# A change to a kernel

A Trainium2 kernel in Tile for eight cores. Each change is traced through the code before it is run; then its result is given, and at the end why.

## The inputs

From the reference program:

~~~python
D_MODEL = 2048
BATCH = 1
SEQ = 512
DEPTH = 1
GRID_W = 64
HEAD_DIM = 128
MIX_WIDTH = D_MODEL
NA_WIDTH = MIX_WIDTH // 2
DA_WIDTH = MIX_WIDTH - NA_WIDTH
NA_HEADS = NA_WIDTH // HEAD_DIM
DA_HEADS = DA_WIDTH // HEAD_DIM
DA_QK_DIM = HEAD_DIM // 2
NA_WIN_ROWS_MAX = 8
NA_WIN_COLS = 16
T5_BUCKETS = 32
T5_MAX_DIST = 128
D_FF = -(-8 * D_MODEL // (3 * 256)) * 256
Q_BLOCK = 128
EPS = 1e-6
PROJ_WIDTH = 3 * NA_WIDTH + 2 * DA_HEADS * 2 * DA_QK_DIM + DA_WIDTH
kernel_name = "hybrid_na_diffattn_adaln_block"
_drawn_inputs = setup_float32
def setup_float32(seed: int = 0) -> dict:
    key = jax.random.key(0)
    ks = jax.random.split(key, 20)
    f32 = jnp.float32
    D = D_MODEL
    nrm = lambda k, shape, s: jax.random.normal(k, shape, f32) * s
    return {
        "x": nrm(ks[0], (BATCH, SEQ, D), 1.0),
        "c": nrm(ks[1], (BATCH, D), 1.0),
        "w_ada": nrm(ks[2], (DEPTH, D, 6 * D), 0.5 * D ** -0.5),
        "b_ada": nrm(ks[3], (DEPTH, 6 * D), 0.01),
        "norm1_g": 1.0 + nrm(ks[4], (DEPTH, D), 0.02),
        "w_in": nrm(ks[5], (DEPTH, D, PROJ_WIDTH), D ** -0.5),
        "na_rpb": nrm(ks[6], (DEPTH, NA_HEADS, 2 * NA_WIN_ROWS_MAX - 1, 2 * NA_WIN_COLS - 1), 0.5),
        "na_out_g": 1.0 + nrm(ks[7], (DEPTH, NA_WIDTH), 0.02),
        "da_lambda": nrm(ks[8], (DEPTH, 4, DA_QK_DIM), 0.1),
        "da_subln_g": 1.0 + nrm(ks[9], (DEPTH, HEAD_DIM), 0.02),
        "t5_table": nrm(ks[10], (T5_BUCKETS, DA_HEADS), 0.5),
        "w_out": nrm(ks[11], (DEPTH, MIX_WIDTH, D), MIX_WIDTH ** -0.5),
        "norm2_g": 1.0 + nrm(ks[12], (DEPTH, D), 0.02),
        "w_gate": nrm(ks[13], (DEPTH, D, D_FF), D ** -0.5),
        "w_up": nrm(ks[14], (DEPTH, D, D_FF), D ** -0.5),
        "w_down": nrm(ks[15], (DEPTH, D_FF, D), D_FF ** -0.5),
        "final_g": 1.0 + nrm(ks[16], (D,), 0.02),
    }
def setup_float32(seed=0):
    import zlib
    import numpy as np
    out = dict(_drawn_inputs(seed))
    spreads = {}
    factors = {'b_ada': 3.978,
     'norm1_g': 8.0,
     'na_out_g': 8.0,
     'da_lambda': 5.745,
     'da_subln_g': 8.0,
     't5_table': 2.825,
     'norm2_g': 8.0,
     'final_g': 2.906}
    for name, (base, spread) in spreads.items():
        noise = np.random.default_rng([zlib.crc32(name.encode()), seed]).standard_normal(out[name].shape)
        drawn = base * np.exp(spread * noise) if base else spread * noise
        out[name] = __import__('jax').numpy.asarray(drawn.astype(out[name].dtype))
    for name, factor in factors.items():
        out[name] = (out[name] * factor).astype(out[name].dtype)
    return out
def setup_inputs():
    return {k: jnp.asarray(v).astype(jnp.bfloat16) for k, v in setup_float32(0).items()}
~~~

## The kernel

This version passes the check below. Parts that the changes do not touch are left out, as marked.

~~~python
import concourse.bass as bass
from concourse import mybir
BF = mybir.dt.bfloat16
HF = mybir.dt.float16
F32 = mybir.dt.float32
AF = mybir.ActivationFunctionType
OP = mybir.AluOpType
AX = mybir.AxisListType
EPS = 1e-6
NEG = -1.0e30
ALL = ("core_a", "core_b", "hbm")
T5_STARTS = [(-511, 15), (-90, 14), (-63, 13), (-45, 12), (-31, 11), (-22, 10), (-15, 9), (-11, 8),
# ... lines 13 to 15 left out
def input_shard_spec():
    return {
# ... lines 18 to 24 left out
        "w_down": (None, None, ALL),
        "final_g": (ALL,),
    }
def kernel(tc, ins, outs):
    nc = tc.nc
    V, S, G, T, Y = nc.vector, nc.scalar, nc.gpsimd, nc.tensor, nc.sync
    cores = [list(range(8))]
# ... lines 32 to 37 stand in the diff
    queue = []
    def load(dst, src, depth=4, after=None):
        i = Y.dma_start(out=dst, in_=src)
        if len(queue) >= depth:
            dep(i, queue[-depth])
        if after is not None:
# ... lines 44 to 50 stand in the diff
          PEo):
        NB = {"pj": 3, "sc": 2, "tr": 2, "mi": 1}
        def bank(shape, dt, name, tag="mi"):
            return ps.tile(shape, dt, name=name, tag=tag, bufs=NB[tag])
        MA = sb.tile([128, 8, 2], F32, name="MA")
        MB = sb.tile([128, 8, 2], F32, name="MB")
        M2 = sb.tile([128, 8, 4], F32, name="M2")
        ODA = sb.tile([128, 8, 512], BF, name="ODA", tag="r6", bufs=2)
        ONA = sb.tile([128, 8, 512], BF, name="ONA", tag="r6", bufs=2)
# ... lines 60 to 67 stand in the diff
            o = apos[0]
# ... lines 69 to 77 stand in the diff
                n = dst.shape[1]
                e = nhalf[:] if n == 1 else nhalf[:].to_broadcast([128, n])
                G.tensor_tensor(out=dst, in0=src, in1=e, op=OP.pow)
            def rsqrt_eps(dst, src, scale=1.0):
                V.tensor_scalar(out=dst, in0=src, scalar1=scale, scalar2=EPS, op0=OP.mult, op1=OP.add)
                pw(dst, dst)
            def gather(cc, k, dst, src, pat="R p f -> S p R f"):
                inc = cc.remote_dma_broadcast_einops(dst, src, remote_sem=cc.sems[k], repeat=pat)
                cc.wait_inc(cc.sems[k], inc, acquire=[dst])
# ... lines 87 to 92 stand in the diff
            brow2 = sb.tile([4, 256], BF, name="brow2")
            ad1 = [sb.tile([128, 16, 256], BF, name=f"ad1{s}", tag="r4", bufs=2) for s in range(2)]
            winv = ins["w_in"][0].rearrange("(k p) f -> p k f", p=128)
            SEG = [3072, 4096, 5120, 0, 1024, 2048]
            wi = sb.tile([128, 16, 6, 128], BF, name="wi", tag="r1", bufs=1)
            def load_wi(k0, k1, segs):
                for s in segs:
                    load(wi[:, k0:k1, s, :], winv[:, k0:k1, bass.ds(pid * 128 + SEG[s], 128)])
# ... lines 101 to 130 stand in the diff
            G.affine_select(out=ident[:], in_=onesb[:], pattern=[[-1, 128]], compare_op=OP.is_equal, fill=0.0,
                            base=0, channel_multiplier=1)
            id16 = sb.tile([128, 128], HF, name="id16")
            V.tensor_copy(out=id16[:], in_=ident[:])
            flip = sb.tile([128, 128], BF, name="flip")
            G.affine_select(out=flip[:], in_=onesb[:], pattern=[[1, 128]], compare_op=OP.is_equal, fill=0.0,
                            base=-127, channel_multiplier=1)
            onef = sb.tile([128, 1], F32, name="onef")
            V.memset(onef[:], 1.0)
            def spread(nm, parts, scale, n):
                sums = sb.tile([128, n], F32, name="su" + nm)
                V.tensor_reduce(out=sums[:], in_=parts, axis=AX.X, op=OP.add)
                rsqrt_eps(sums[:], sums[:], scale=scale)
                dia = sb.tile([128, n, 128], F32, name="di" + nm, tag="dia", bufs=1)
                pb_ = bank([128, n, 128], F32, "pb" + nm, "tr")
                for i in range(n):
                    V.tensor_scalar(out=dia[:, i], in0=ident[:], scalar1=sums[:, i:i + 1], scalar2=None, op0=OP.mult)
                    T.matmul(pb_[:, i], lhsT=onef[:].to_broadcast([128, 128]), rhs=dia[:, i], start=True, stop=True)
                return pb_[:].rearrange("p a b -> p (a b)")
# ... lines 150 to 158 left out
            V.tensor_scalar(out=ec[:], in0=ec[:], scalar1=1.0, scalar2=None, op0=OP.add)
            V.reciprocal(out=ec[:], in_=ec[:])
            cs = sb.tile([128, 16], HF, name="cs")
            V.tensor_tensor(out=cs[:], in0=pc[:, 0:16], in1=ec[:], op=OP.mult)
            gn1 = sb.tile([128, 16], F32, name="gn1")
            V.tensor_copy(out=gn1[:], in_=pc[:, 16:32])
            def gemv(dst, w, c0, br, bs, bh):
# ... lines 166 to 171 stand in the diff
                pm = bank([128, 2], F32, f"pm{s}")
                for h in range(2):
                    gemv(pm[:, h:h + 1], ad1[s], 128 * h, brow, s, h)
# ... lines 175 to 184 stand in the diff
                    if k % 3 == 1:
                        S.activation(xT[:, kt], xT[:, kt], AF.Identity, scale=a1[:, kt:kt + 1], bias=sh)
                    else:
                        V.tensor_scalar(out=xT[:, kt], in0=xT[:, kt], scalar1=a1[:, kt:kt + 1], scalar2=sh,
                                        op0=OP.mult, op1=OP.add)
            mod1(0)
# ... lines 191 to 256 stand in the diff
            V.tensor_reduce(out=lr[:], in_=lm[:], axis=AX.X, op=OP.add)
            le = sb.tile([128, 2], F32, name="le")
            S.activation(le[:], lr[:], AF.Exp)
            nlam = sb.tile([128, 1], F32, name="nlam")
            V.scalar_tensor_tensor(out=nlam[:], in0=le[:, 1:2], scalar=0.2, in1=le[:, 0:1], op0=OP.subtract, op1=OP.subtract)
            pqd, pkd = bank([128, 512], F32, "pqd", "pj"), bank([128, 512], F32, "pkd", "pj")
            pvd = bank([128, 4, 128], F32, "pvd", "pj")
# ... lines 264 to 282 left out
            gcol = sb.tile([128, 4], F32, name="gcol")
# ... lines 284 to 289 left out
            od = sb.tile([128, 512], BF, name="od")
# ... lines 291 to 293 left out
            def da_scores(qt):
                for m in range(2):
                    s_ = bank([128, 512], F32, f"sd{qt}{m}", "sc")
                    T.matmul(s_[:], lhsT=qd[64 * m:64 * m + 64, 128 * qt:128 * qt + 128], rhs=kd[64 * m:64 * m + 64, :],
                             start=True, stop=False)
                    T.matmul(s_[:], lhsT=flip[:], rhs=W5[:, 384 - 128 * qt:896 - 128 * qt], start=False, stop=True)
                    V.tensor_reduce(out=nmx[:, qt, m:m + 1], in_=s_[:], axis=AX.X, op=OP.max, negate=True)
                    S.activation(pbuf[m][qt % 2], s_[:], AF.Exp, bias=nmx[:, qt, m:m + 1], accum_out=sm[:, qt, m:m + 1])
            def da_mix(qt):
# ... lines 303 to 307 left out
                pt = bank([128, 4, 128], F32, f"ptd{qt}", "tr")
                first = None
                for k in range(4):
                    for m in range(2):
                        a = T.matmul(pt[:, k], lhsT=pbuf[m][qt % 2][:, 128 * k:128 * k + 128], rhs=d[:, m],
# ... lines 313 to 315 left out
                        elif m == 0:
                            dep(a, first, False)
                V.tensor_copy(out=aT[:, :, 128 * qt:128 * qt + 128], in_=pt[:])
# ... lines 319 to 336 stand in the diff
            kn_ = [0]
            def nk(n):
                for k in range(kn_[0], kn_[0] + n):
                    for p, s in ((pqn, 3), (pkn, 4), (pvn, 5)):
                        T.matmul(p[:], lhsT=wi[:, k, s], rhs=hT[:, k], start=(k == 0), stop=(k == 15))
# ... lines 342 to 365 stand in the diff
            vnT = at(512)
            S.activation(qn.rearrange("p (h r c) -> p h r c", h=8, r=8), pqn[:].rearrange("p (r h c) -> p h r c", r=8, h=8),
                         AF.Copy, scale=128.0 ** -0.5)
            V.tensor_copy(out=kn.rearrange("p (h r c) -> p h r c", h=8, r=8),
                          in_=pkn[:].rearrange("p (r h c) -> p h r c", r=8, h=8))
            S.copy(out=vnT.rearrange("p (h r c) -> p h r c", h=8, r=8), in_=pvn[:].rearrange("p (r h c) -> p h r c", r=8, h=8))
            nmn = sb.tile([128, 4], F32, name="nmn")
# ... lines 373 to 399 stand in the diff
            def na_scores(j):
                w = 128 if j == 0 else 256
                s_ = bank([128, 256], F32, f"sn{j}", "sc")
                if j == 0:
                    T.matmul(s_[0:64, 0:128], lhsT=qn[:, 0:64], rhs=kn[:, 0:128], start=True, stop=False)
                    T.matmul(s_[64:128, 0:128], lhsT=qn[:, 448:512], rhs=kn[:, 384:512], start=True, stop=False)
                    T.matmul(s_[0:64, 0:128], lhsT=flip[:, 0:64], rhs=BA, start=False, stop=True)
                    T.matmul(s_[64:128, 0:128], lhsT=flip[:, 64:128], rhs=BA, start=False, stop=True)
                else:
                    T.matmul(s_[:], lhsT=qn[:, 128 * j - 64:128 * j + 64], rhs=kn[:, 128 * j - 128:128 * j + 128],
                             start=True, stop=False)
# ... lines 411 to 432 stand in the diff
            xTo = sb.tile([128, 2, 512], BF, name="xTo")
            def mod2(i):
                a, j, bs = ((0, 0, 2), (0, 1, 4), (1, 0, 3))[i]
                for h in range(2):
                    gemv(pm2[:, 2 * i + h:2 * i + h + 1], ad2[a], 256 * j + 128 * h, brow2, bs - 2, h)
            def mod2_done():
# ... lines 439 to 445 stand in the diff
                    T.transpose(pt[:, t], xo[:, t, 128 * j:128 * j + 128], ident[:])
                V.tensor_copy(out=xTo[:, j], in_=pt[:].rearrange("p a b -> p (a b)"))
            base = sb.tile([128, 2, 512], F32, name="base", tag="k4")
            def da_base(th, j):
                pd = bank([128, 256], F32, f"pmd{th}{j}", "pj")
                for R in range(8):
                    T.matmul(pd[:], lhsT=wo[:, 8 + R, 128 * j:128 * j + 128], rhs=ODA[:, R, 256 * th:256 * th + 256],
# ... lines 453 to 501 stand in the diff
                pd = bank([128, 256], F32, f"pmn{th}{j}", "pj")
                for R in range(8):
                    T.matmul(pd[:], lhsT=wo[:, R, 128 * j:128 * j + 128], rhs=ONA[:, R, 256 * th:256 * th + 256],
                             start=(R == 0), stop=(R == 7))
                t_ = sb.tile([128, 256], F32, name=f"tm{th}{j}", tag="f1", bufs=3)
                V.scalar_tensor_tensor(out=t_[:], in0=pd[:], scalar=g1c[:, j:j + 1], in1=rn[:, 256 * th:256 * th + 256],
                                       op0=OP.mult, op1=OP.mult)
                V.tensor_tensor(out=x2p[:, th, j], in0=t_[:], in1=base[:, j, 256 * th:256 * th + 256], op=OP.add)
# ... lines 510 to 512 left out
            def x2_sums(th):
                psx = bank([128, 2], F32, f"psx{th}", "tr")
                colsum(psx, [sqx[th][:, 0], sqx[th][:, 1]], 2)
                sxc = sb.tile([128, 2], F32, name=f"sxc{th}")
                V.tensor_copy(out=sxc[:], in_=psx[:])
                gather(c1, 10 + th, S2R[:, th], sxc[:])
# ... lines 519 to 556 stand in the diff
                for k in range(16):
                    t_ = sb.tile([128, 256], BF, name=f"ht{th}{k}", tag="ht", bufs=3)
                    V.tensor_tensor(out=t_[:], in0=X2R[:, th, k // 2, k % 2], in1=r2[:], op=OP.mult)
                    if k % 2 == 0:
                        S.activation(h2[:, k, 256 * th:256 * th + 256], t_[:], AF.Identity,
                                     scale=M2[:, k // 2, k % 2:k % 2 + 1], bias=M2[:, k // 2, 2 + k % 2:3 + k % 2])
                    else:
                        V.tensor_scalar(out=h2[:, k, 256 * th:256 * th + 256], in0=t_[:],
# ... lines 565 to 571 stand in the diff
                    b = T.matmul(pt[:, 1], lhsT=w[:, 704 + 128 * i:832 + 128 * i], rhs=r, start=False, stop=(k == 15),
                                 skip_group_check=True)
                    if k == 0:
                        dep(b, a, False)
                else:
                    T.matmul(pt[:, 0], lhsT=gu5[:, k], rhs=r,
                             start=(k == 0), stop=(k == 15))
            def finish_ff(cc, k, pt, th, i):
                n = 128 if i < 5 else 64
                s_ = sb.tile([128, 256], BF, name=f"sl{th}{i}", tag="sl", bufs=2)
# ... lines 582 to 586 left out
                else:
# ... lines 588 to 590 left out
                    d0, d1 = FFb[th][0:64, 9:17], FFb[th][64:128, 8:16]
                    inc = cc.remote_dma_broadcast_einops(d0, f_[0:64], remote_sem=cc.sems[k], repeat="R p f -> S p R f")
                    inc += cc.remote_dma_broadcast_einops(d1, f_[0:64], remote_sem=cc.sems[k], repeat="R p f -> S p R f")
                    cc.wait_inc(cc.sems[k], inc, acquire=[d0, d1])
            make_h2(0)
            pts = [bank([128, 2, 256], F32, f"gu0{i}", ("pj", "pj", "pj", "sc")[i]) for i in range(4)]
# ... lines 597 to 619 stand in the diff
            for t in range(4):
                th, o = t // 2, 128 * (t % 2)
                pd = bank([128, 256], F32, f"pdn{t}", "pj")
                n = 0
                for i in range(5):
                    for R in range(8):
# ... lines 626 to 645 left out
~~~

## The check

Each version is built for the chip and then run in the instruction-level simulator with its race detector on. The run must end, and the outputs must be finite and agree with the reference within bounds. A version can fail by a data race, a semaphore race, a deadlock, NaN or inf, wrong values, a read of memory that it has not written, or a refusal by the build. The simulator fills memory that was never written with NaN and refuses most reads of bytes that still belong to an earlier tile. Tile gives a tile its slot at its first write; tiles of one tag take their slots in the order in which the code first writes them, while other ready work may be reordered; a deadlock over slots is found when the kernel is built. The race detector takes semaphore waits and drains, with what follows from them, as order. Queue order serves between TensorE's matmuls and transposes, except in the row-tile case below; on another engine it does not order a compute instruction's write after an earlier compute instruction's read, whatever the distance. It also counts as data races, when nothing orders them, two engines on one PSUM bank and 32-partition quadrant, reads included; two matmuls from different row tiles of one tiling mode into one bank and quadrant; and two Pool instructions in which different Q7 cores both read or both write the same 16 partitions, the cores being counted from each operand's start partition. A wait on an engine's compute instruction covers its earlier compute instructions. Most reads of SBUF or PSUM bytes last written under another tensor's name are refused, padding included.

## Change 1, to the kernel above

~~~diff
--- before.py
+++ after.py
@@ -32,6 +32,8 @@
     pid = Y.partition_id()
     out = outs[0][0]
     def dep(a, b, sync=True):
+        if not sync:
+            return
         tc.add_manual_dep(a.ins, b.ins.name, mybir.DependencyInfo(
             mybir.DependencyClass.Sync if sync else mybir.DependencyClass.NoSync,
             mybir.DependencyReason.DATA), reason="order")
@@ -44,7 +46,7 @@
             dep(i, after)
         queue.append(i)
         return i
-    PEo = tc.manual_schedule(engines={mybir.EngineType.PE})
+    PEo = tc.manual_schedule()
     with (tc.sbuf_pool(name="sb", bufs=1) as sb,
           tc.psum_pool(name="ps", bufs=1) as ps,
           tc.tile_pool(name="dr", bufs=1, space=bass.MemoryType.DRAM) as dr,
@@ -60,8 +62,6 @@
         SNA = sb.tile([128, 8, 4], F32, name="SNA")
         X2R = sb.tile([128, 2, 8, 2, 256], BF, name="X2R", tag="r7", bufs=1)
         S2R = sb.tile([128, 2, 8, 2], F32, name="S2R")
-        FFa = [sb.tile([128, 4, 8, 256], BF, name="FFa0")]
-        FFb = [sb.tile([128, 17, 256], BF, name="FFb0")]
         arena = sb.tile([128, 12736], BF, name="arena", tag="r5", bufs=1)
         apos = [0]
         def at(n, dt=HF):
@@ -69,9 +69,8 @@
             apos[0] += n
             assert apos[0] <= 12736
             return arena[:, o:o + n].bitcast(dt)
-        with tc.collective(replica_groups=cores, sems=18, stream="one",
-                           shared_outs=[MA[:], MB[:], M2[:], ODA[:], ONA[:], SNA[:], X2R[:], S2R[:],
-                                        FFa[0][:], FFb[0][:]]) as c1:
+        with tc.collective(replica_groups=cores, sems=12, stream="one",
+                           shared_outs=[MA[:], MB[:], M2[:], ODA[:], ONA[:], SNA[:], X2R[:], S2R[:]]) as c1:
             nhalf = sb.tile([128, 1], F32, name="nhalf")
             V.memset(nhalf[:], -0.5)
             def pw(dst, src):
@@ -87,6 +86,10 @@
             cg = sb.tile([32, 128], BF, name="cg")
             S.dma_start(out=cg[0:16, :], in_=ins["c"][0].rearrange("(k p) -> k p", p=128))
             S.dma_start(out=cg[16:32, :], in_=ins["norm1_g"][0].rearrange("(k p) -> k p", p=128))
+            trow = sb.tile([1, 32], BF, name="trow")
+            S.dma_start(out=trow[:], in_=ins["t5_table"][:, :].rearrange("a b -> b a"))
+            rp = sb.tile([15, 31], BF, name="rp")
+            S.dma_start(out=rp[:], in_=ins["na_rpb"][0, 0])
             wav = ins["w_ada"][0].rearrange("(k p) f -> p k f", p=128)
             poff = pid * 256 + (pid // 4) * 1024
             brow = sb.tile([2, 256], BF, name="brow")
@@ -101,30 +104,33 @@
             def load_ad1(s):
                 for h in range(2):
                     load(ad1[s][:, 8 * h:8 * h + 8], wav[:, 8 * h:8 * h + 8, bass.ds(poff + 1024 * s, 256)])
+            xa = sb.tile([128, 4, 2048], BF, name="xa", tag="r2", bufs=2)
+            xn = sb.tile([128, 4, 2048], HF, name="xn", tag="r2", bufs=2)
+            xv = ins["x"][0].rearrange("(t p) f -> p t f", p=128)
             load_ad1(0)
             for s in range(2):
                 Y.dma_start(out=brow[s:s + 1, :], in_=ins["b_ada"][:, bass.ds(poff + 1024 * s, 256)])
-            xa = sb.tile([128, 4, 2048], BF, name="xa", tag="r2", bufs=2)
-            xn = sb.tile([128, 4, 2048], HF, name="xn", tag="r2", bufs=2)
-            xv = ins["x"][0].rearrange("(t p) f -> p t f", p=128)
             for t in range(4):
                 load(xa[:, t], xv[:, t])
             load_wi(0, 4, range(3))
             load_ad1(1)
-            trow = sb.tile([1, 32], BF, name="trow")
-            Y.dma_start(out=trow[:], in_=ins["t5_table"][:, :].rearrange("a b -> b a"))
-            rp = sb.tile([15, 31], BF, name="rp")
-            Y.dma_start(out=rp[:], in_=ins["na_rpb"][0, 0])
             load_wi(4, 8, range(3))
             load_wi(8, 12, range(3))
             load_wi(12, 16, range(3))
-            lamt = sb.tile([128, 4, 64], BF, name="lamt")
-            Y.dma_start(out=lamt[:].rearrange("p a b -> p (a b)"),
-                        in_=ins["da_lambda"][:, :, :].rearrange("o a b -> o (a b)").to_broadcast([128, 256]))
-            grow = sb.tile([4, 128], BF, name="grow")
-            Y.dma_start(out=grow[0:2], in_=ins["norm2_g"][0].rearrange("(k p) -> k p", p=128))
-            Y.dma_start(out=grow[2:3], in_=ins["na_out_g"][:, :])
-            Y.dma_start(out=grow[3:4], in_=ins["da_subln_g"][:, :])
+            for hh in range(2):
+                load_wi(8 * hh, 8 * hh + 4, range(3, 6))
+                load_wi(8 * hh + 4, 8 * hh + 8, range(3, 6))
+            for s in range(2, 6):
+                Y.dma_start(out=brow2[s - 2:s - 1, :], in_=ins["b_ada"][:, bass.ds(pid * 256 + 2048 * s, 256)])
+            xo = sb.tile([128, 4, 256], BF, name="xo", tag="xo")
+            load(xo[:], xv[:, :, bass.ds(pid * 256, 256)])
+            ad2 = [sb.tile([128, 16, 512], BF, name="ad2a", tag="ffa"), sb.tile([128, 16, 256], BF, name="ad2b", tag="ffb")]
+            def load_ad2(t, j, s):
+                for h in range(2):
+                    load(t[:, 8 * h:8 * h + 8, 256 * j:256 * j + 256], wav[:, 8 * h:8 * h + 8, bass.ds(pid * 256 + 2048 * s, 256)])
+            load_ad2(ad2[0], 0, 2)
+            load_ad2(ad2[0], 1, 4)
+            load_ad2(ad2[1], 0, 3)
             onesb = sb.tile([128, 128], BF, name="onesb")
             V.memset(onesb[:], 1.0)
             ident = sb.tile([128, 128], BF, name="ident")
@@ -166,6 +172,39 @@
                 for k in range(16):
                     T.matmul(dst, lhsT=w[:, k, c0:c0 + 128], rhs=cs[:, k:k + 1], start=(k == 0), stop=False)
                 T.matmul(dst, lhsT=br[:, 128 * bh:128 * bh + 128], rhs=ident[0:br.shape[0], bs:bs + 1], start=False, stop=True)
+            Fr = sb.tile([1, 1024], BF, name="Fr", tag="row", bufs=1)
+            for (s0, b), (s1, _) in zip(T5_STARTS[:-1], T5_STARTS[1:]):
+                V.tensor_copy(out=Fr[:, s0 + 511:s1 + 511], in_=trow[:, b:b + 1].to_broadcast([1, s1 - s0]))
+            V.memset(Fr[:, 1023:1024], 0.0)
+            PB = sb.tile([15, 48], BF, name="PB")
+            V.memset(PB[:], NEG)
+            V.tensor_copy(out=PB[:, 15:31], in_=rp[:, 7:23])
+            Fd = dr.tile([1, 1024], BF, name="Fd")
+            Pd = dr.tile([15, 48], BF, name="Pd")
+            EB = dr.tile([16, 15, 32], BF, name="EB")
+            EA = dr.tile([2, 8, 15, 16], BF, name="EA")
+            W5 = at(896, BF)
+            tB = at(256, BF).rearrange("p (a b) -> p a b", a=8)
+            tA = at(128, BF).rearrange("p (a b) -> p a b", a=8)
+            BB = at(256, BF)
+            BA = at(128, BF)
+            pda, rda, eb, ea, fda = Pd[:], ins["na_rpb"][0, 0], EB[:], EA[:], Fd[:]
+            def tables(n):
+                if n == 0:
+                    S.dma_start(out=Fd[:], in_=Fr[:])
+                    S.dma_start(out=Pd[:], in_=PB[:])
+                    for h in range(2):
+                        S.dma_start(out=EA[h], in_=bass.AP(rda.tensor, rda.offset + 8 - 8 * h, [[1, 8], [31, 15], [1, 16]]))
+                elif n == 1:
+                    S.dma_start(out=W5, in_=bass.AP(fda.tensor, fda.offset, [[1, 128], [1, 896]]))
+                    S.dma_start(out=EB[:], in_=bass.AP(pda.tensor, pda.offset, [[1, 16], [48, 15], [1, 32]]))
+                    for h in range(2):
+                        S.dma_start(out=tA[64 * h:64 * h + 64].rearrange("p a b -> p (a b)"),
+                                    in_=bass.AP(ea.tensor, ea.offset + (1 - h) * 8 * 240, [[16, 8], [240, 8], [1, 128]]))
+                else:
+                    for h in range(2):
+                        S.dma_start(out=tB[64 * h:64 * h + 64].rearrange("p a b -> p (a b)"),
+                                    in_=bass.AP(eb.tensor, eb.offset + h * 8 * 480, [[32, 8], [480, 8], [1, 256]]))
             a1 = sb.tile([128, 16], F32, name="a1")
             def mod1(s):
                 M = (MA, MB)[s]
@@ -175,10 +214,10 @@
                 mp = sb.tile([128, 2], F32, name=f"mp{s}")
                 V.tensor_copy(out=mp[:], in_=pm[:])
                 gather(c1, s, M[:], mp[:])
+            def modulate(s):
+                M = (MA, MB)[s]
                 V.scalar_tensor_tensor(out=a1[:, 8 * s:8 * s + 8], in0=M[:, 4:8, :].rearrange("p a b -> p (a b)"), scalar=1.0,
                                        in1=gn1[:, 8 * s:8 * s + 8], op0=OP.add, op1=OP.mult)
-            def modulate(s):
-                M = (MA, MB)[s]
                 for k in range(8):
                     kt = 8 * s + k
                     sh = M[:, k // 2, (k % 2):(k % 2) + 1]
@@ -191,66 +230,72 @@
             xT = sb.tile([128, 16, 512], HF, name="xT", tag="r3", bufs=1)
             ms = sb.tile([128, 4, 2], F32, name="ms")
             rx = sb.tile([128, 4], F32, name="rx")
-            for t in range(4):
-                S.activation(xn[:, t, 0:1024], xa[:, t, 0:1024], AF.Square, scale=2048.0 ** -0.5, accum_out=ms[:, t, 0:1])
-                V.tensor_tensor_reduce(out=xn[:, t, 1024:2048], in0=xa[:, t, 1024:2048], in1=xa[:, t, 1024:2048],
+            CA = 1280
+            def x_stat(t):
+                S.activation(xn[:, t, 0:CA], xa[:, t, 0:CA], AF.Square, scale=2048.0 ** -0.5, accum_out=ms[:, t, 0:1])
+                V.tensor_tensor_reduce(out=xn[:, t, CA:2048], in0=xa[:, t, CA:2048], in1=xa[:, t, CA:2048],
                                        scale=1.0 / 2048, scalar=0.0, op0=OP.mult, op1=OP.add, accum_out=ms[:, t, 1:2])
+            def x_rs(t):
                 V.tensor_scalar(out=rx[:, t:t + 1], in0=ms[:, t, 0:1], scalar1=ms[:, t, 1:2], scalar2=EPS, op0=OP.add, op1=OP.add)
                 pw(rx[:, t:t + 1], rx[:, t:t + 1])
+            def x_tr(t):
                 V.tensor_scalar(out=xn[:, t], in0=xa[:, t], scalar1=rx[:, t:t + 1], scalar2=None, op0=OP.mult)
                 for h in range(2):
-                    pt = bank([128, 8, 128], HF, f"pt{t}{h}", "tr")
+                    pt = bank([128, 8, 128], HF, f"pt{t}{h}", ("tr", "sc")[h])
                     for k in range(8):
                         T.transpose(pt[:, k], xn[:, t, (8 * h + k) * 128:(8 * h + k + 1) * 128], id16[:])
-                    if h == 0:
-                        V.tensor_copy(out=xT[:, 8 * h:8 * h + 8, 128 * t:128 * t + 128], in_=pt[:])
-                    else:
-                        S.copy(out=xT[:, 8 * h:8 * h + 8, 128 * t:128 * t + 128], in_=pt[:])
+                    xp.append(pt)
+            def x_ev(t):
+                V.tensor_copy(out=xT[:, 0:8, 128 * t:128 * t + 128], in_=xp[2 * t][:])
+                S.copy(out=xT[:, 8:16, 128 * t:128 * t + 128], in_=xp[2 * t + 1][:])
+            xp = []
+            x_stat(0)
+            x_rs(0)
+            tables(0)
+            x_stat(1)
+            x_tr(0)
+            x_rs(1)
+            x_ev(0)
+            x_stat(2)
+            x_tr(1)
+            x_rs(2)
+            tables(1)
+            x_ev(1)
+            x_stat(3)
+            x_tr(2)
+            x_rs(3)
+            x_ev(2)
+            x_tr(3)
+            x_ev(3)
             modulate(0)
             mod1(1)
+            tables(2)
+            lamt = sb.tile([128, 4, 64], BF, name="lamt")
+            S.dma_start(out=lamt[:].rearrange("p a b -> p (a b)"),
+                        in_=ins["da_lambda"][:, :, :].rearrange("o a b -> o (a b)").to_broadcast([128, 256]))
+            grow = sb.tile([4, 128], BF, name="grow")
+            S.dma_start(out=grow[0:2], in_=ins["norm2_g"][0].rearrange("(k p) -> k p", p=128))
+            S.dma_start(out=grow[2:3], in_=ins["na_out_g"][:, :])
+            S.dma_start(out=grow[3:4], in_=ins["da_subln_g"][:, :])
             modulate(1)
             hT = xT
-            Fr = sb.tile([1, 1024], BF, name="Fr", tag="row", bufs=2)
-            for (s0, b), (s1, _) in zip(T5_STARTS[:-1], T5_STARTS[1:]):
-                G.tensor_copy(out=Fr[:, s0 + 511:s1 + 511], in_=trow[:, b:b + 1].to_broadcast([1, s1 - s0]))
-            G.memset(Fr[:, 1023:1024], 0.0)
-            Fd = dr.tile([1, 1024], BF, name="Fd")
-            Y.dma_start(out=Fd[:], in_=Fr[:])
-            W5 = at(896, BF)
-            fda = Fd[:]
-            Y.dma_start(out=W5, in_=bass.AP(fda.tensor, fda.offset, [[1, 128], [1, 896]]))
-            PB = sb.tile([15, 48], BF, name="PB")
-            G.memset(PB[:], NEG)
-            G.tensor_copy(out=PB[:, 15:31], in_=rp[:, 7:23])
-            Pd = dr.tile([15, 48], BF, name="Pd")
-            Y.dma_start(out=Pd[:], in_=PB[:])
-            Rd = dr.tile([15, 31], BF, name="Rd")
-            Y.dma_start(out=Rd[:], in_=rp[:])
-            tB = at(256, BF).rearrange("p (a b) -> p a b", a=8)
-            tA = at(128, BF).rearrange("p (a b) -> p a b", a=8)
-            pda, rda = Pd[:], Rd[:]
-            EB = dr.tile([16, 15, 32], BF, name="EB")
-            EA = dr.tile([2, 8, 15, 16], BF, name="EA")
-            Y.dma_start(out=EB[:], in_=bass.AP(pda.tensor, pda.offset, [[1, 16], [48, 15], [1, 32]]))
-            for h in range(2):
-                Y.dma_start(out=EA[h], in_=bass.AP(rda.tensor, rda.offset + 8 - 8 * h, [[1, 8], [31, 15], [1, 16]]))
-            eb, ea = EB[:], EA[:]
-            for h in range(2):
-                Y.dma_start(out=tB[64 * h:64 * h + 64].rearrange("p a b -> p (a b)"),
-                            in_=bass.AP(eb.tensor, eb.offset + h * 8 * 480, [[32, 8], [480, 8], [1, 256]]))
-                Y.dma_start(out=tA[64 * h:64 * h + 64].rearrange("p a b -> p (a b)"),
-                            in_=bass.AP(ea.tensor, ea.offset + (1 - h) * 8 * 240, [[16, 8], [240, 8], [1, 128]]))
-            BB = at(256, BF)
+            wo = sb.tile([128, 16, 256], BF, name="wo", tag="r4", bufs=2)
+            wov = ins["w_out"][0].rearrange("(k p) f -> p k f", p=128)
+            for h in (1, 0):
+                load(wo[:, 8 * h:8 * h + 8], wov[:, 8 * h:8 * h + 8])
+            gu = [sb.tile([128, 5, 1408], BF, name=f"gu{q}", tag="r2", bufs=2) for q in range(2)]
+            gu.append(sb.tile([128, 6, 1408], BF, name="gu2", tag="r1", bufs=1))
+            wgv = ins["w_gate"][0].rearrange("(k p) f -> p k f", p=128)
+            wuv = ins["w_up"][0].rearrange("(k p) f -> p k f", p=128)
+            def load_gu(q, k0, n, depth):
+                k = 5 * q + k0
+                load(gu[q][:, k0:k0 + n, 0:704], wgv[:, k:k + n], depth)
+                load(gu[q][:, k0:k0 + n, 704:1408], wuv[:, k:k + n], depth)
+            for q in range(2):
+                load_gu(q, 0, 2, 4)
+                load_gu(q, 2, 3, 4)
             G.tensor_copy(out=BB.rearrange("p (h r c) -> p h r c", r=8, c=8), in_=tB.rearrange("p r (h c) -> p h r c", c=8))
-            BA = at(128, BF)
             G.tensor_copy(out=BA.rearrange("p (h r c) -> p h r c", r=8, c=8), in_=tA.rearrange("p r (h c) -> p h r c", c=8))
-            for hh in range(2):
-                load_wi(8 * hh, 8 * hh + 4, range(3, 6))
-                load_wi(8 * hh + 4, 8 * hh + 8, range(3, 6))
-            for s in range(2, 6):
-                Y.dma_start(out=brow2[s - 2:s - 1, :], in_=ins["b_ada"][:, bass.ds(pid * 256 + 2048 * s, 256)])
-            xo = sb.tile([128, 4, 256], BF, name="xo", tag="xo")
-            load(xo[:], xv[:, :, bass.ds(pid * 256, 256)])
             lm = sb.tile([128, 2, 64], F32, name="lm", tag="f1", bufs=3)
             lr = sb.tile([128, 2], F32, name="lr")
             V.tensor_tensor(out=lm[:], in0=lamt[:, 0:4:2], in1=lamt[:, 1:4:2], op=OP.mult)
@@ -319,18 +364,19 @@
             obuf = [at(128) for _ in range(2)]
             ssd = sb.tile([128, 4], F32, name="ssd")
             obs = {}
+            pos = {}
             def da_out(qt):
                 po = bank([128, 128], F32, f"po{qt}", "mi")
                 for k in range(4):
                     T.matmul(po[:], lhsT=aT[:, k, 128 * qt:128 * qt + 128], rhs=vd[:, k], start=(k == 0), stop=(k == 3))
+                S.activation(obuf[qt % 2], po[:], AF.Square, scale=128.0 ** -0.5, accum_out=ssd[:, qt:qt + 1])
+                rsqrt_eps(ssd[:, qt:qt + 1], ssd[:, qt:qt + 1])
+                pos[qt] = po
+            def da_fin(qt):
                 ob = obuf[qt % 2]
-                S.activation(ob, po[:], AF.Square, scale=128.0 ** -0.5, accum_out=ssd[:, qt:qt + 1])
-                rsqrt_eps(ssd[:, qt:qt + 1], ssd[:, qt:qt + 1])
-                V.tensor_scalar(out=ob, in0=po[:], scalar1=ssd[:, qt:qt + 1], scalar2=None, op0=OP.mult)
-                obs[qt] = ob
-            def da_fin(qt):
+                V.tensor_scalar(out=ob, in0=pos[qt][:], scalar1=ssd[:, qt:qt + 1], scalar2=None, op0=OP.mult)
                 pt = bank([128, 128], HF, f"pto{qt}", "tr")
-                T.transpose(pt[:], obs[qt], id16[:])
+                T.transpose(pt[:], ob, id16[:])
                 V.tensor_scalar(out=od[:, 128 * qt:128 * qt + 128], in0=pt[:], scalar1=g08[:, 0:1], scalar2=None, op0=OP.mult)
             pqn, pkn = bank([128, 512], F32, "pqn", "pj"), bank([128, 512], F32, "pkn", "pj")
             pvn = bank([128, 512], F32, "pvn", "pj")
@@ -342,24 +388,34 @@
                 kn_[0] += n
             nk(1)
             da_scores(0)
-            nk(3)
+            nk(2)
             da_scores(1)
             nk(2)
             da_mix(0)
             nk(1)
             da_out(0)
-            nk(1)
             da_mix(1)
             nk(1)
+            da_scores(2)
             da_fin(0)
+            nk(1)
             da_out(1)
-            da_scores(2)
-            nk(3)
+            nk(2)
             da_fin(1)
             gather(c1, 3, ODA[:, :, 0:256], od[:, 0:256])
             da_scores(3)
-            nk(4)
+            nk(1)
             da_mix(2)
+            nk(1)
+            da_out(2)
+            nk(1)
+            da_mix(3)
+            da_fin(2)
+            nk(1)
+            da_out(3)
+            nk(2)
+            da_fin(3)
+            gather(c1, 4, ODA[:, :, 256:512], od[:, 256:512])
             qn = at(512)
             kn = at(512)
             vn = at(512).rearrange("p (a b) -> p a b", a=4)
@@ -373,27 +429,19 @@
             smn = sb.tile([128, 4], F32, name="smn")
             rsn = sb.tile([128, 4], F32, name="rsn")
             pon = bank([128, 512], F32, "pon", "pj")
-            ad2 = [sb.tile([128, 16, 512], BF, name=f"ad2{s}", tag="r2", bufs=2) for s in range(2)]
-            def load_ad2(s):
-                i, j = {2: (0, 0), 4: (0, 1), 3: (1, 0), 5: (1, 1)}[s]
-                for h in range(2):
-                    load(ad2[i][:, 8 * h:8 * h + 8, 256 * j:256 * j + 256],
-                         wav[:, 8 * h:8 * h + 8, bass.ds(pid * 256 + 2048 * s, 256)])
-            for s in (2, 4, 3):
-                load_ad2(s)
-            wo = sb.tile([128, 16, 256], BF, name="wo", tag="r4", bufs=2)
-            wov = ins["w_out"][0].rearrange("(k p) f -> p k f", p=128)
-            for h in (1, 0):
-                load(wo[:, 8 * h:8 * h + 8], wov[:, 8 * h:8 * h + 8])
-            load_ad2(5)
-            gu = [sb.tile([128, 8, 1408], BF, name="gu0", tag="r1", bufs=1), sb.tile([128, 8, 1408], BF, name="gu1", tag="r5", bufs=1)]
-            wgv = ins["w_gate"][0].rearrange("(k p) f -> p k f", p=128)
-            wuv = ins["w_up"][0].rearrange("(k p) f -> p k f", p=128)
-            for k in range(0, 16, 2):
-                load(gu[k // 8][:, k % 8:k % 8 + 2, 0:704], wgv[:, k:k + 2])
-                load(gu[k // 8][:, k % 8:k % 8 + 2, 704:1408], wuv[:, k:k + 2])
+            load_gu(2, 0, 2, 3)
+            load_gu(2, 2, 2, 3)
+            load_gu(2, 4, 2, 3)
             gfb = sb.tile([128, 256], BF, name="gfb")
             Y.dma_start(out=gfb[:], in_=ins["final_g"][:].rearrange("(o f) -> o f", o=1).to_broadcast([128, 256]))
+            wd = [sb.tile([128, 11, 256], BF, name=f"wd{q}", tag=("r4" if q < 2 else "r6"), bufs=2) for q in range(4)]
+            wdv = ins["w_down"][0]
+            def load_wd(q):
+                for R in (2 * q, 2 * q + 1):
+                    z = R % 2
+                    load(wd[q][:, 5 * z:5 * z + 5], wdv[704 * R:704 * R + 640].rearrange("(i p) f -> p i f", p=128))
+                    load(wd[q][64 * z:64 * z + 64, 10], wdv[704 * R + 640:704 * R + 704])
+            load_wd(0)
             pnb = [at(256) for _ in range(4)]
             pTn = [at(256).rearrange("p (a b) -> p a b", a=2) for _ in range(4)]
             dgn = [at(128) for _ in range(4)]
@@ -411,22 +459,28 @@
                     T.matmul(s_[:], lhsT=flip[:], rhs=BB, start=False, stop=True)
                 V.tensor_reduce(out=nmn[:, j:j + 1], in_=s_[:, 0:w], axis=AX.X, op=OP.max, negate=True)
                 S.activation(pnb[j][:, 0:w], s_[:, 0:w], AF.Exp, bias=nmn[:, j:j + 1], accum_out=smn[:, j:j + 1])
-            def na_rest(j):
+            def na_mix(j):
                 w = 128 if j == 0 else 256
                 V.reciprocal(out=rsn[:, j:j + 1], in_=smn[:, j:j + 1])
                 V.tensor_scalar(out=dgn[j], in0=id16[:], scalar1=rsn[:, j:j + 1], scalar2=None, op0=OP.mult)
                 pt = bank([128, 2, 128], F32, f"ptn{j}", "tr")
                 for b in range(w // 128):
                     T.matmul(pt[:, b], lhsT=pnb[j][:, 128 * b:128 * b + 128], rhs=dgn[j], start=True, stop=True)
+                V.tensor_copy(out=pTn[j][:, 0:w // 128], in_=pt[:, 0:w // 128])
+            sqn = sb.tile([128, 512], BF, name="sqn", tag="sq", bufs=2)
+            def na_out(j):
                 pT = pTn[j]
-                V.tensor_copy(out=pT[:, 0:w // 128], in_=pt[:, 0:w // 128])
                 if j == 0:
                     T.matmul(pon[:, 0:64], lhsT=vn[:, 0], rhs=pT[:, 0, 0:64], start=True, stop=True)
                     T.matmul(pon[:, 448:512], lhsT=vn[:, 3], rhs=pT[:, 0, 64:128], start=True, stop=True)
+                    sl = [slice(0, 64), slice(448, 512)]
                 else:
                     for b in range(2):
                         T.matmul(pon[:, 128 * j - 64:128 * j + 64], lhsT=vn[:, j - 1 + b], rhs=pT[:, b],
                                  start=(b == 0), stop=(b == 1))
+                    sl = [slice(128 * j - 64, 128 * j + 64)]
+                for z in sl:
+                    S.activation(sqn[:, z], pon[:, z], AF.Square)
             pm2 = bank([128, 6], F32, "pm2", "pj")
             g1c = sb.tile([128, 2], F32, name="g1c")
             m2p = sb.tile([128, 4], F32, name="m2p")
@@ -439,7 +493,6 @@
                 V.tensor_copy(out=g1c[:], in_=pm2[:, 0:2])
                 V.scalar_tensor_tensor(out=m2p[:, 0:2], in0=pm2[:, 2:4], scalar=1.0, in1=gcol[:, 0:2], op0=OP.add, op1=OP.mult)
                 V.tensor_copy(out=m2p[:, 2:4], in_=pm2[:, 4:6])
-                gather(c1, 2, M2[:], m2p[:])
             def xown(j):
                 pt = bank([128, 4, 128], BF, f"pxo{j}", "tr")
                 for t in range(4):
@@ -453,49 +506,50 @@
                              start=(R == 0), stop=(R == 7))
                 V.scalar_tensor_tensor(out=base[:, j, 256 * th:256 * th + 256], in0=pd[:], scalar=g1c[:, j:j + 1],
                                        in1=xTo[:, j, 256 * th:256 * th + 256], op0=OP.mult, op1=OP.add)
-            xown(0)
-            xown(1)
+            mod2(0)
+            na_scores(0)
+            na_scores(1)
             pvt = bank([128, 4, 128], HF, "pvt", "tr")
             for b in range(4):
                 T.transpose(pvt[:, b], vnT[:, 128 * b:128 * b + 128], id16[:])
             S.copy(out=vn, in_=pvt[:])
-            na_scores(0)
-            na_scores(1)
-            mod2(0)
-            da_out(2)
-            na_rest(0)
             na_scores(2)
-            da_mix(3)
-            na_rest(1)
+            na_mix(0)
+            na_mix(1)
             na_scores(3)
             mod2(1)
-            da_fin(2)
-            na_rest(2)
-            da_out(3)
+            na_out(0)
+            na_out(1)
+            na_mix(2)
             mod2(2)
+            na_mix(3)
+            na_out(2)
+            xown(0)
+            na_out(3)
             mod2_done()
-            na_rest(3)
             onp = sb.tile([128, 512], BF, name="onp")
             pn_nat = pon[:].rearrange("p (h r c) -> p r h c", h=8, r=8)
             on_nat = onp[:].rearrange("p (r h c) -> p r h c", r=8, h=8)
-            sqn = sb.tile([128, 512], BF, name="sqn", tag="sq", bufs=2)
-            sq_nat = sqn[:].rearrange("p (r h c) -> p r h c", r=8, h=8)
-            for th in range(2):
-                V.tensor_scalar(out=on_nat[:, 4 * th:4 * th + 4], in0=pn_nat[:, 4 * th:4 * th + 4],
-                                scalar1=gcol[:, 2:3], scalar2=None, op0=OP.mult)
-                gather(c1, 5 + th, ONA[:, :, 256 * th:256 * th + 256], onp[:, 256 * th:256 * th + 256])
-            S.activation(sq_nat, pn_nat, AF.Square)
-            da_fin(3)
-            gather(c1, 4, ODA[:, :, 256:512], od[:, 256:512])
+            V.tensor_scalar(out=on_nat[:, 0:4], in0=pn_nat[:, 0:4], scalar1=gcol[:, 2:3], scalar2=None, op0=OP.mult)
+            S.activation(on_nat[:, 4:8], pn_nat[:, 4:8], AF.Copy, scale=gcol[:, 2:3])
+            gather(c1, 5, ONA[:, :, 0:256], onp[:, 0:256])
             psn = bank([128, 4], F32, "psn", "tr")
             colsum(psn, [sqn[:]], 4)
             snc = sb.tile([128, 4], F32, name="snc")
             V.tensor_copy(out=snc[:], in_=psn[:])
             gather(c1, 7, SNA[:], snc[:])
+            gather(c1, 6, ONA[:, :, 256:512], onp[:, 256:512])
+            gather(c1, 2, M2[:], m2p[:])
+            xown(1)
             da_base(0, 0)
             da_base(0, 1)
+            ad2c = sb.tile([128, 16, 256], BF, name="ad2c", tag="ffb")
+            load_ad2(ad2c, 0, 5)
+            da_base(1, 0)
+            da_base(1, 1)
             rn = sb.tile([128, 512], F32, name="rn")
-            V.tensor_copy(out=rn[:], in_=spread("n", SNA[:].rearrange("p r t -> p t r"), 1.0 / 1024, 4))
+            pbn = spread("n", SNA[:].rearrange("p r t -> p t r"), 1.0 / 1024, 4)
+            V.tensor_copy(out=rn[:].rearrange("p (r h c) -> p r h c", r=8, h=8), in_=pbn.rearrange("p (h r c) -> p r h c", h=8, r=8))
             x2p = sb.tile([128, 2, 2, 256], BF, name="x2p")
             sqx = [sb.tile([128, 2, 256], BF, name=f"sqx{th}", tag="sq", bufs=2) for th in range(2)]
             def na_proj(th, j):
@@ -519,38 +573,41 @@
             na_proj(0, 0)
             na_proj(0, 1)
             x2_send(0)
-            da_base(1, 0)
-            da_base(1, 1)
+            na_proj(1, 0)
             x2_sums(0)
-            na_proj(1, 0)
             na_proj(1, 1)
             x2_send(1)
             pg2 = bank([128, 256], F32, "pg2")
-            for k in range(16):
-                T.matmul(pg2[:], lhsT=cs[:, k:k + 1].to_broadcast([128, 128]), rhs=ad2[1][:, k, 256:512], start=(k == 0), stop=False)
+            for k in range(8):
+                T.matmul(pg2[:], lhsT=cs[:, k:k + 1].to_broadcast([128, 128]), rhs=ad2c[:, k], start=(k == 0), stop=False)
+            x2_sums(1)
+            for k in range(8, 16):
+                T.matmul(pg2[:], lhsT=cs[:, k:k + 1].to_broadcast([128, 128]), rhs=ad2c[:, k], start=False, stop=False)
             T.matmul(pg2[:], lhsT=ident[0:4, 3:4].to_broadcast([4, 128]), rhs=brow2[:], start=False, stop=True)
             g2b = sb.tile([128, 256], F32, name="g2b")
             V.tensor_copy(out=g2b[:], in_=pg2[:])
-            x2_sums(1)
+            for q in range(1, 4):
+                load_wd(q)
+            sdum = sb.tile([128, 1], F32, name="sdum")
+            S.activation(sdum[:], onef[:], AF.Silu)
             x2t = sb.tile([128, 4, 256], BF, name="x2t", tag="xo")
             def x2_tok(t):
                 pt = bank([128, 2, 128], BF, f"px{t}", "tr")
                 for j in range(2):
                     T.transpose(pt[:, j], x2p[:, t // 2, j, 128 * (t % 2):128 * (t % 2) + 128], ident[:])
                 V.tensor_copy(out=x2t[:, t], in_=pt[:].rearrange("p a b -> p (a b)"))
-            x2_tok(0)
-            x2_tok(1)
+        FFa = [sb.tile([128, 4, 8, 256], BF, name="FFa0", tag="ffa")]
+        FFb = [sb.tile([128, 17, 256], BF, name="FFb0", tag="ffb")]
+        FF1 = sb.tile([128, 49, 256], BF, name="FF1", tag="r5", bufs=1)
+        FFa.append(FF1[:, 0:32].rearrange("p (i r) f -> p i r f", i=4))
+        FFb.append(FF1[:, 32:49])
+        with tc.collective(replica_groups=cores, sems=12, stream="one", shared_outs=[FFa[0][:], FFb[0][:], FF1[:]]) as c2:
             h2 = sb.tile([128, 16, 512], BF, name="h2", tag="r3", bufs=1)
-            wd = [sb.tile([128, 11, 256], BF, name=f"wd{q}", tag=("r4" if q < 2 else "r6"), bufs=2) for q in range(4)]
-            wdv = ins["w_down"][0]
-            for R in range(8):
-                z = R % 2
-                load(wd[R // 2][:, 5 * z:5 * z + 5], wdv[704 * R:704 * R + 640].rearrange("(i p) f -> p i f", p=128))
-                load(wd[R // 2][64 * z:64 * z + 64, 10], wdv[704 * R + 640:704 * R + 704])
             gu5 = sb.tile([128, 16, 128], BF, name="gu5", tag="k4")
-            for q in range(2):
+            for q in range(3):
+                n = gu[q].shape[1]
                 for z in range(2):
-                    G.tensor_copy(out=gu5[:, 8 * q:8 * q + 8, 64 * z:64 * z + 64], in_=gu[q][:, :, 640 + 704 * z:704 + 704 * z])
+                    G.tensor_copy(out=gu5[:, 5 * q:5 * q + n, 64 * z:64 * z + 64], in_=gu[q][:, :, 640 + 704 * z:704 + 704 * z])
             def make_h2(th):
                 r2 = sb.tile([128, 256], HF, name=f"r2b{th}", tag="r2b")
                 V.tensor_copy(out=r2[:], in_=spread(f"x{th}", S2R[:, th].rearrange("p r t -> p t r"), 1.0 / 2048, 2))
@@ -565,7 +622,7 @@
                                         scalar1=M2[:, k // 2, k % 2:k % 2 + 1], scalar2=M2[:, k // 2, 2 + k % 2:3 + k % 2],
                                         op0=OP.mult, op1=OP.add)
             def mm(pt, th, i, k):
-                w = gu[k // 8][:, k % 8]
+                w = gu[min(k // 5, 2)][:, k - 5 * min(k // 5, 2)]
                 r = h2[:, k, 256 * th:256 * th + 256]
                 if i < 5:
                     a = T.matmul(pt[:, 0], lhsT=w[:, 128 * i:128 * i + 128], rhs=r, start=(k == 0), stop=(k == 15))
@@ -597,23 +654,21 @@
             for k in range(16):
                 for i in range(4):
                     mm(pts[i], 0, i, k)
+                if k == 7:
+                    make_h2(1)
             for i in range(4):
-                finish_ff(c1, 12 + i, pts[i], 0, i)
-            def rest(cc, k0, th, i):
+                finish_ff(c2, i, pts[i], 0, i)
+            def rest(th, i):
                 pt = bank([128, 2, 256], F32, f"gu{th}{i}", "sc" if i % 2 == 0 else "pj")
                 for k in range(16):
                     mm(pt, th, i, k)
-                finish_ff(cc, k0, pt, th, i)
-            rest(c1, 16, 0, 4)
-            make_h2(1)
-            x2_tok(2)
-            x2_tok(3)
-            rest(c1, 17, 0, 5)
-        FFa.append(sb.tile([128, 4, 8, 256], BF, name="FFa1", tag="r2", bufs=2))
-        FFb.append(sb.tile([128, 17, 256], BF, name="FFb1", tag="r2", bufs=2))
-        with tc.collective(replica_groups=cores, sems=6, stream="one", shared_outs=[FFa[1][:], FFb[1][:]]) as c2:
+                finish_ff(c2, 6 * th + i, pt, th, i)
+            rest(0, 4)
+            rest(0, 5)
+            for t in range(4):
+                x2_tok(t)
             for i in range(6):
-                rest(c2, i, 1, i)
+                rest(1, i)
         FIN = sb.tile([128, 4, 8, 129], F32, name="FIN", tag="r7", bufs=1)
         ot = sb.tile([128, 4, 2048], BF, name="ot", tag="r3", bufs=1)
         with tc.collective(replica_groups=cores, sems=4, stream="one", shared_outs=[FIN[:]]) as c3:
~~~

### Trace

1. Hunks in order.
 - `dep` returns when `sync` is false. `manual_schedule()` loses its engine list.
 - FFa0/FFb0 move to tags ffa/ffb, and FF1 (r5) replaces the FFa1/FFb1 pair.
 - c1 `sems` go 18 to 12; c2 `sems` go 6 to 12.
 - trow and rp go to the Scalar queue. Loads of xa, wi, brow2, xo and ad2 move earlier.
 - T5 and bias tables move to `tables(n)`; `Rd` is dropped; Fr and PB are built on Vector.
 - a1 moves from `mod1` to `modulate`. The x phase is split, and its second PSUM half uses tag sc.
 - wo and gu load early; gu becomes 5+5+6 slabs.
 - `da_fin` reads `po` itself. The nk interleave changes.
 - wd0 loads early. `na_rest` is split, and sqn keeps pon's column order.
 - The gathers are reordered. ad2c is new in ffb, and `sdum` is a spare Silu.
 - c2 now covers h2 and both FFN halves.

2. Dropped NoSync edges. Do matmuls that share a bank lose their order? In `mm`, `b` (start=False) must follow `a` at k=0, whose start clears the bank's bits. In `da_mix` the edge is to `first`. Both pairs are TensorE instructions written in that order, and PE was already under a manual schedule, so the order stands. Load throttling calls `dep(i, queue[-depth])` with the default sync=True.

3. With every engine in written order, the slot hang to look for is a tile whose first write is written ahead of the last read of the tile whose slot it takes. Tags by hand:
 - r2 (2 slots): xa and xn are last read in `x_tr(3)`; the gu0/gu1 loads follow.
 - r4 (2): ad1 is read in mod1(0) and mod1(1); then wo, then wd0 take the two slots. wd1 loads after `na_proj(1, 1)`, wo's last reader.
 - r1 (1): wi is last read by nk. The counts are 1+2+2+1+1+1+2+1+1+1+1+2 = 16, so k reaches 15 and stop fires; gu2 loads afterwards.
 - ffb (1): ad2b is last read in mod2(2), ad2c is loaded after `da_base(0, 1)` and read by pg2, then FFb0. ffa: ad2a is read in mod2(0) and mod2(1), then FFa0.
 - r6: wd2/wd3 are loaded after the last ODA and ONA reads. xo: x2t follows xown(1). k4: gu5 follows base's reads.
 
 No printed tag has a reversed pair.

4. PSUM slots.
 - mi (1 bank): po0 is live from `da_out(0)` to `da_fin(0)`, which precedes `da_out(1)`. po1 ends at `da_fin(1)`; po2 ends at `da_fin(2)`, which precedes `da_out(3)`. pg2 comes later. Lines 303-307 of `da_mix(3)` are left out.
 - x phase: `x_tr(0)`, `x_tr(1)` and `x_tr(2)` each take one tr and one sc bank. x_ev(0) is written before x_tr(1), so at most one pair awaits evacuation.
 - pj (3): pqn, pkn and pvn are evacuated; pm2 is written first (mod2(0)), pon second (na_out(0)), and da_base cycles the third. pm2 is freed at mod2_done, pon after the onp writes.
 - FFN: pts take three pj and one sc; rest(0,4) takes the other sc. make_h2(1) at k=7 uses tr only, so the open groups keep their bits.

5. Ping-pong buffers. `da_scores(2)` overwrites pbuf[.][0]: da_mix(0) is written before it. `da_scores(3)` overwrites index 1 after da_mix(1). obuf[0] is rewritten by da_out(2) after da_fin(0)'s transpose. These are tracked dependencies.

6. pon is read while still being filled. Does `S.activation(sqn[:, z], pon[:, z], AF.Square)` collide with the next na_out's matmuls? It is the same tile and the same bank, and Tile serializes two engines on one bank within a tensor. The later start flag clears bits, not data, as the Trainium skill's PSUM page says, and each column group finishes before the next begins. The Vector and Scalar halves of onp both read pon and are serialized the same way. z covers 0-64, 448-512, 64-192, 192-320 and 320-448: all 512 columns.

7. Does token order survive? sqn is now in (h r c). psn, SNA and pbn follow that order, and the rn copy views pbn as `p (h r c) -> p r h c` into rn's (r h c). onp is (r h c) too, so `rn[:, 256*th...]` matches ONA. Correct.

8. Tables. EA is read from `rda = ins["na_rpb"][0, 0]` with the row step 31 that Rd had; the last element is 8+7+14·31+15 = 464 of 465. Its offset comes from `rda.offset`. tA's last is 112+1680+127 = 1919 of 1920 per half. Fd, Pd and EB are each written in an earlier `tables` call than their read. The arena calls total 896+256+128+256+128 as before, so the assert keeps its sum.

9. Could Scalar wait for something behind itself? tables(0) needs Fr and PB from Vector, which need trow and rp, issued near the start on Scalar's queue. tables(1) needs the DMAs of tables(0), and tables(2) needs EB. Nothing there depends on a later Scalar instruction. Vector's a1 read of M moved after the x phase and still follows the gather's `wait_inc`.

10. Semaphores. Printed c1 indices are 0-7, 10 and 11; x2_send's lie in omitted lines. c2 uses `6 * th + i`, from 0 to 11, against 12. The sum of `sems` stays 24 before c3, and no printed index leaves its range.

11. FF1 and gu. FF1 is 49·256 = 12544 elements in a 12736-element slot; views 0:32 and 32:49 are disjoint. i=5 fills lower halves 9-16 and upper halves 8-15, so a full slot at 9, 11, 13 or 15 has both halves written. The down-projection's indexing is in omitted lines, but FFb's shape is unchanged. Remote writes into reused slots are declared in c2's `shared_outs`, as FFa1/FFb1 in r2 were. gu: k=4 gives slab 0 row 4, k=5 slab 1 row 0, k=15 slab 2 row 5. gu5 copies 5·q to 5·q+n: 0-4, 5-9, 10-15.

12. Space: ffa needs 16 KiB and ffb 8704 B, replacing the old untagged FF tiles; r1, r2 and r5 maxima stay wi, xa and arena. Row falls to one buffer. Legality: `AF.Copy` with `scale=gcol[:, 2:3]` is a per-partition pointer scale, which the Trainium skill's ScalarE page allows. Vector's Fr copies run within partition 0. Pool touches only SBUF.

13. Forecast: no printed line gives a fault. The riskiest access is remote data landing in ffa, ffb and r5 slots that held ad2 and the arena; `shared_outs=[FFa[0][:], FFb[0][:], FF1[:]]`, opened after their last local readers, closes it. The all-engine manual order is next, closed by step 3. A pass is expected.

Verdict before the run: it passes the check (chance of passing: 77 in 100).

### Result

The version passed the check.

## Why change 1 passed

A near version deadlocked:

~~~text
concourse.bass_interp.DeadlockException: Deadlock detected!
Tile gu1_186 (needed by I-192, InstDMACopy from kernel.py::42) is waiting for a slot of tag 'r2' of pool 'sb' (bufs=2); all of that tag's slots are held by gu0_185, xa_132.
If the tiles on a line above must be live at the same time, raise bufs= for their tag or give some of them another tag.
Core 0, ins I-193, InstDMACopy from kernel.py::42 deadlocked waiting for instruction I-192, InstDMACopy from kernel.py::42 to start in instruction I-193
Core 0, ins I-194, InstDMACopy from kernel.py::42 deadlocked waiting for instruction I-193, InstDMACopy from kernel.py::42 to start in instruction I-194
[cut]
~~~

From that version to this one:

~~~diff
--- before.py
+++ after.py
@@ -132,19 +132,4 @@
             load_ad2(ad2[0], 1, 4)
             load_ad2(ad2[1], 0, 3)
-            wo = sb.tile([128, 16, 256], BF, name="wo", tag="r4", bufs=2)
-            wov = ins["w_out"][0].rearrange("(k p) f -> p k f", p=128)
-            for h in (1, 0):
-                load(wo[:, 8 * h:8 * h + 8], wov[:, 8 * h:8 * h + 8])
-            gu = [sb.tile([128, 5, 1408], BF, name=f"gu{q}", tag="r2", bufs=2) for q in range(2)]
-            gu.append(sb.tile([128, 6, 1408], BF, name="gu2", tag="r1", bufs=1))
-            wgv = ins["w_gate"][0].rearrange("(k p) f -> p k f", p=128)
-            wuv = ins["w_up"][0].rearrange("(k p) f -> p k f", p=128)
-            def load_gu(q, k0, n, depth):
-                k = 5 * q + k0
-                load(gu[q][:, k0:k0 + n, 0:704], wgv[:, k:k + n], depth)
-                load(gu[q][:, k0:k0 + n, 704:1408], wuv[:, k:k + n], depth)
-            for q in range(2):
-                load_gu(q, 0, 2, 4)
-                load_gu(q, 2, 3, 4)
             onesb = sb.tile([128, 128], BF, name="onesb")
             V.memset(onesb[:], 1.0)
@@ -295,4 +280,19 @@
             modulate(1)
             hT = xT
+            wo = sb.tile([128, 16, 256], BF, name="wo", tag="r4", bufs=2)
+            wov = ins["w_out"][0].rearrange("(k p) f -> p k f", p=128)
+            for h in (1, 0):
+                load(wo[:, 8 * h:8 * h + 8], wov[:, 8 * h:8 * h + 8])
+            gu = [sb.tile([128, 5, 1408], BF, name=f"gu{q}", tag="r2", bufs=2) for q in range(2)]
+            gu.append(sb.tile([128, 6, 1408], BF, name="gu2", tag="r1", bufs=1))
+            wgv = ins["w_gate"][0].rearrange("(k p) f -> p k f", p=128)
+            wuv = ins["w_up"][0].rearrange("(k p) f -> p k f", p=128)
+            def load_gu(q, k0, n, depth):
+                k = 5 * q + k0
+                load(gu[q][:, k0:k0 + n, 0:704], wgv[:, k:k + n], depth)
+                load(gu[q][:, k0:k0 + n, 704:1408], wuv[:, k:k + n], depth)
+            for q in range(2):
+                load_gu(q, 0, 2, 4)
+                load_gu(q, 2, 3, 4)
             G.tensor_copy(out=BB.rearrange("p (h r c) -> p h r c", r=8, c=8), in_=tB.rearrange("p r (h c) -> p h r c", c=8))
             G.tensor_copy(out=BA.rearrange("p (h r c) -> p h r c", r=8, c=8), in_=tA.rearrange("p r (h c) -> p h r c", c=8))
~~~

The easiest place to break was tag `r2`, with two slots for `xa`, `xn`, `gu0` and `gu1`. The deciding rule is Tile's, visible in part in the message: a tile takes its slot at its first write, first writes of one tag follow code order, and a slot returns only after its tile's last reader.

The near version wrote the `load_gu` loop before the x phase. `xa` held one slot, `gu0` took the other, and `gu1` came next, ahead of `xn`. The message says so: `gu1_186` waits while the slots are "held by gu0_185, xa_132". `xa` is freed only after `x_stat` and `x_tr` read it, yet both write `xn`, whose first write was queued behind `gu1`. The cut message does not name `xn`, but with `gu0` and `xa` in both slots `xn` could have none.

The passing version puts `load_gu(q, 0, 2, 4)` after `modulate(1)`. By then `x_stat(0)` has given `xn` its slot and `x_tr(3)` is written, so both slots come free with nothing waiting on `gu0` or `gu1`. What the later `Y` loads block is not needed by the x phase, whose own loads are all written before them. The moved `wo` loads share `r4` with `ad1`; the message shows no fault there.

On a chip. No chip run of this version is shown, and a pass in the simulator leaves that open.

The trace in hindsight. Step 3 decided it: it states the reversed-order test and applies it to `r2`, giving the line that holds, "the gu0/gu1 loads follow". Its nk total of 16 recounts.

Step 4 is false in "da_base cycles the third": by `da_base(0, 0)`, `mod2_done` and the `onp` and `sqn` reads are all written, so `pm2` and `pon` have had their last printed readers and all three `pj` banks can serve. The slip is harmless. Step 1 is also false that loads of `xa` move earlier: only the `tile()` calls of `xa` and `xn` and the line of `xv` move, while `load(xa[:, t], xv[:, t])` still follows `load_ad1(0)` and the `brow` transfers. That slip is harmless too.

Steps 2, 4, 10 and 11 partly rest on left-out lines (the edge to `first`, `da_mix`, `x2_send`, the down-projection). The pass settles those doubts for the simulator, as it does step 13's remote landings.

To carry over. When loads are hoisted earlier, list each tag's first writes in code order: no tile may take and keep the tag's last free slot ahead of one that the last reader of an occupied slot still has to write, unless another of the tag's slots comes free for that one.
